# A change to a kernel

A Trainium2 kernel in Tile for eight cores. Each change is traced through the code before it is run; then its result is given, and at the end why.

## The inputs

From the reference program:

~~~python
D_MODEL = 1024
BATCH = 1
SEQ = 512
DEPTH = 1
CHUNK = 64
N_META = 16
LEAD_PAD = CHUNK - N_META
A_HEADS = 16
A_KV_HEADS = 4
A_GROUP = A_HEADS // A_KV_HEADS
A_HEAD_DIM = 64
WINDOW = 128
WINDOW_CHUNKS = WINDOW // CHUNK
G_HEADS = 8
G_DK = 128
G_DV = 128
CONV_K = 4
FFN_HIDDEN = -(-8 * D_MODEL // (3 * 256)) * 256
ALPHA = (2 * DEPTH) ** 0.25
BETA_INIT = (8 * DEPTH) ** -0.25
A_Q = A_HEADS * A_HEAD_DIM
A_KV = A_KV_HEADS * A_HEAD_DIM
G_QK = G_HEADS * G_DK
G_VW = G_HEADS * G_DV
SPLITS = (A_Q, A_KV, A_KV, G_QK, G_QK, G_VW, G_VW, G_HEADS, G_HEADS, D_MODEL, D_MODEL)
SPLIT_IDX = [int(i) for i in np.cumsum(SPLITS)[:-1]]
PROJ_WIDTH = int(sum(SPLITS))
CONV_CH = 2 * G_QK + G_VW
kernel_name = "hybrid_swa_sink_gdn_gated_merge_deepnorm"
_drawn_inputs = setup_float32
def setup_float32(seed: int = 0) -> dict:
    key = jax.random.key(0)
    ks = jax.random.split(key, 24)
    f32 = jnp.float32
    def nrm(k, shape, scale):
        return jax.random.normal(k, shape, f32) * scale
    dt = jnp.exp(jax.random.uniform(ks[9], (DEPTH, G_HEADS), f32, math.log(1e-3), math.log(1e-1)))
    return {
        'x': nrm(ks[0], (BATCH, SEQ, D_MODEL), 1.0),
        'meta': nrm(ks[1], (N_META, D_MODEL), 1.0),
        'ln_in_g': 1.0 + nrm(ks[2], (D_MODEL,), 0.02),
        'ln_in_b': nrm(ks[3], (D_MODEL,), 0.02),
        'w_in': nrm(ks[4], (DEPTH, D_MODEL, PROJ_WIDTH), D_MODEL ** -0.5),
        'b_in': nrm(ks[5], (DEPTH, PROJ_WIDTH), 0.02),
        'attn_sinks': nrm(ks[6], (DEPTH, A_HEADS), 1.0),
        'conv_w': nrm(ks[7], (DEPTH, CONV_K, CONV_CH), CONV_K ** -0.5),
        'a_log': jnp.log(jax.random.uniform(ks[8], (DEPTH, G_HEADS), f32, 1.0, 16.0)),
        'dt_bias': dt + jnp.log(-jnp.expm1(-dt)),
        'gdn_norm_g': 1.0 + nrm(ks[10], (DEPTH, G_DV), 0.02),
        'w_branch_a': nrm(ks[11], (DEPTH, A_Q, D_MODEL), BETA_INIT * A_Q ** -0.5),
        'w_branch_b': nrm(ks[12], (DEPTH, G_VW, D_MODEL), BETA_INIT * G_VW ** -0.5),
        'w_out': nrm(ks[13], (DEPTH, D_MODEL, D_MODEL), BETA_INIT * D_MODEL ** -0.5),
        'b_out': nrm(ks[14], (DEPTH, D_MODEL), 0.02),
        'ln1_g': 1.0 + nrm(ks[15], (DEPTH, D_MODEL), 0.02),
        'ln1_b': nrm(ks[16], (DEPTH, D_MODEL), 0.02),
        'w_ffn_in': nrm(ks[17], (DEPTH, D_MODEL, 2 * FFN_HIDDEN), D_MODEL ** -0.5),
        'w_ffn_out': nrm(ks[18], (DEPTH, FFN_HIDDEN, D_MODEL), BETA_INIT * FFN_HIDDEN ** -0.5),
        'ln2_g': 1.0 + nrm(ks[19], (DEPTH, D_MODEL), 0.02),
        'ln2_b': nrm(ks[20], (DEPTH, D_MODEL), 0.02),
    }
def setup_float32(seed=0):
    import zlib
    import numpy as np
    out = dict(_drawn_inputs(seed))
    spreads = {}
    factors = {'meta': 4.492,
     'ln_in_b': 2.799,
     'b_in': 8.0,
     'attn_sinks': 200.0,
     'gdn_norm_g': 27.684,
     'b_out': 3.285,
     'ln1_g': 2.746,
     'ln1_b': 2.758,
     'ln2_g': 22.744,
     'ln2_b': 23.696,
     'w_branch_a': 5.884}
    for name, (base, spread) in spreads.items():
        noise = np.random.default_rng([zlib.crc32(name.encode()), seed]).standard_normal(out[name].shape)
        drawn = base * np.exp(spread * noise) if base else spread * noise
        out[name] = __import__('jax').numpy.asarray(drawn.astype(out[name].dtype))
    for name, factor in factors.items():
        out[name] = (out[name] * factor).astype(out[name].dtype)
    return out
def setup_inputs():
    return {k: jnp.asarray(v).astype(jnp.bfloat16) for k, v in setup_float32(0).items()}
~~~

## The kernel

This version passes the check below. Parts that the changes do not touch are left out, as marked.

~~~python
from concourse import mybir
import concourse.bass as bass
BF = mybir.dt.bfloat16
F32 = mybir.dt.float32
AF = mybir.ActivationFunctionType
ALU = mybir.AluOpType
AX = mybir.AxisListType
GROUPS = [list(range(8))]
ALL = ("core_a", "core_b", "hbm")
ALPHA = 2.0 ** 0.25
NEG = -30000.0
TMP2K = {"x0", "x1", "x2", "x3", "xm", "xn", "tg", "ho", "h1", "tgf", "sgf", "y", "Pn", "PT", "wakd", "tz", "w_k", "w_v", "w_q", "w_z", "w_aq", "w_ga", "w_gb"}
BIG = {"w_branch_a", "w_branch_b", "w_out", "part", "prc", "fin"}
TMP1K = {"kTb", "vTb", "qTb", "kTth", "vTth", "qTth", "sqk", "sqq", "zs", "xo", "ma", "mb", "mg", "res", "rs2", "h1b", "yb_", "h1s", "ybs", "ybr", "P1", "P1T"}
ROT = {"Y": 4, "TT": 6, "Tn": 4}
def input_shard_spec():
    return {"w_ffn_out": (None, ALL, None)}
def kernel(tc, ins, outs):
    nc = tc.nc
    out = outs[0]
    pid = nc.partition_id()
    w_in, b_in = ins["w_in"], ins["b_in"]
    with tc.sbuf_pool(name="sb", bufs=1) as sb, tc.psum_pool(name="ps", bufs=8) as ps:
        uid = [0]
        def T(shape, dt=BF, name=None):
            uid[0] += 1
            if name in TMP2K:
                return sb.tile(shape, dt, name=f"{name}_{uid[0]}", tag="tmp2k", bufs=17)
            if name in TMP1K:
                return sb.tile(shape, dt, name=f"{name}_{uid[0]}", tag="tmp1k", bufs=12)
            if name in BIG:
                return sb.tile(shape, dt, name=f"{name}_{uid[0]}", tag="big16k", bufs=3)
            if name in ROT:
                return sb.tile(shape, dt, name=f"{name}_{uid[0]}", tag=name, bufs=ROT[name])
            return sb.tile(shape, dt, name=f"{name or 't'}_{uid[0]}")
        def P(dt=F32, name="p"):
            uid[0] += 1
            return ps.tile([128, 512 if dt == F32 else 1024], dt, name=f"{name}_{uid[0]}", tag="bank")
        V, S, G, PE = nc.vector, nc.scalar, nc.gpsimd, nc.tensor
        def mm(o, l, r, start=True, stop=True, **kw):
            return PE.matmul(o, l, r, start=start, stop=stop, **kw)
        S.preload_act_table_set("natural_log_exp_and_others")
        xt = [T([128, 1024], name=f"x{t}") for t in range(4)]
        xm = T([16, 1024], name="xm")
        for t in range(4):
            (nc.sync if t % 2 == 0 else nc.scalar).dma_start(out=xt[t][:], in_=ins["x"][0, t * 128:(t + 1) * 128, :])
        nc.sync.dma_start(out=xm[:], in_=ins["meta"][:, :])
        rows = T([48, 128], name="rows")
        G.dma_start(out=rows[0:8, :], in_=ins["ln_in_g"].rearrange("(k p) -> k p", p=128))
        G.dma_start(out=rows[8:16, :], in_=ins["ln_in_b"].rearrange("(k p) -> k p", p=128))
        G.dma_start(out=rows[16:20, :], in_=b_in[0, 1536:1536 + 4096].rearrange("(k c) -> k c", c=1024)[:, bass.ds(pid * 128, 128)])
        G.dma_start(out=rows[20:22, :], in_=b_in[0, 5648:5648 + 2048].rearrange("(k c) -> k c", c=1024)[:, bass.ds(pid * 128, 128)])
        G.dma_start(out=rows[22:23, :], in_=b_in[0:1, bass.ds(pid * 128, 128)])
        kv = pid // 2
        G.dma_start(out=rows[23:24, 0:64], in_=b_in[0:1, bass.ds(kv * 64 + 1024, 64)])
        G.dma_start(out=rows[23:24, 64:128], in_=b_in[0:1, bass.ds(kv * 64 + 1024, 64)])
        G.dma_start(out=rows[24:36, :], in_=ins["conv_w"][0].rearrange("j (k c) -> j k c", c=1024)[:, :, bass.ds(pid * 128, 128)])
        G.dma_start(out=rows[36:37, :], in_=ins["gdn_norm_g"][0:1, :])
        r1 = T([1, 512], name="r1")
        G.dma_start(out=r1[:, 0:1], in_=b_in[0:1, bass.ds(pid + 5632, 1)])
        G.dma_start(out=r1[:, 1:2], in_=b_in[0:1, bass.ds(pid + 5640, 1)])
        G.dma_start(out=r1[:, 2:3], in_=ins["dt_bias"][0:1, bass.ds(pid, 1)])
        G.dma_start(out=r1[:, 64:128], in_=b_in[0:1, bass.ds(kv * 64 + 1280, 64)])
        G.dma_start(out=r1[:, 128:256], in_=b_in[0:1, bass.ds(pid * 128 + 4608, 128)])
        alog = T([128, 1], name="alog")
        G.dma_start(out=alog[:], in_=ins["a_log"][0:1, bass.ds(pid, 1)].to_broadcast([128, 1]))
        snk = T([128, 1], name="snk")
        for hh in range(2):
            G.dma_start(out=snk[hh * 64:(hh + 1) * 64, :], in_=ins["attn_sinks"][0:1, bass.ds(pid * 2 + hh, 1)].to_broadcast([64, 1]))
        wab = T([128, 8, 2], name="wab")
        def wload(eng, col0, width=128, mult=None, name="w"):
            t_ = T([128, 8, width], name=name)
            off = (pid * 128 if mult is None else mult) + col0
            eng.dma_start(out=t_[:], in_=w_in[0, :, bass.ds(off, width)].rearrange("(k p) c -> p k c", p=128))
            return t_
        with nc.allow_non_contiguous_dma(reason="two columns"):
            nc.scalar.dma_start(out=wab[:, :, 0:1], in_=w_in[0, :, bass.ds(pid + 5632, 1)].rearrange("(k p) c -> p k c", p=128))
            nc.scalar.dma_start(out=wab[:, :, 1:2], in_=w_in[0, :, bass.ds(pid + 5640, 1)].rearrange("(k p) c -> p k c", p=128))
        w_k = wload(nc.sync, 2560, name="w_k")
        w_v = wload(nc.scalar, 3584, name="w_v")
        w_q = wload(nc.sync, 1536, name="w_q")
        w_z = wload(nc.scalar, 4608, name="w_z")
        w_aq = wload(nc.sync, 0, name="w_aq")
        w_ak = wload(nc.scalar, 1024, 64, kv * 64, name="w_ak")
        w_av = wload(nc.sync, 1280, 64, kv * 64, name="w_av")
        w_ga = wload(nc.scalar, 5648, name="w_ga")
        w_gb = wload(nc.sync, 6672, name="w_gb")
        xo = T([128, 512], name="xo")
        for hf in range(2):
            nc.scalar.dma_start(out=xo[hf * 64:(hf + 1) * 64, :], in_=ins["x"][0, bass.ds(pid * 64, 64), hf * 512:(hf + 1) * 512])
        def bload(eng, ap1, name):
            t_ = T([128, 512], name=name)
            for hf in range(2):
                eng.dma_start(out=t_[hf * 64:(hf + 1) * 64, :], in_=ap1[0:1, hf * 512:(hf + 1) * 512].to_broadcast([64, 512]))
            return t_
        lig = bload(nc.sync, ins["ln_in_g"][:].unsqueeze(0), "lig")
        lib = bload(nc.scalar, ins["ln_in_b"][:].unsqueeze(0), "lib")
        bo = bload(nc.sync, ins["b_out"], "bo")
        def wfull(eng, name):
            t_ = T([128, 8, 1024], name=name)
            for k in range(0, 8, 2):
                eng.dma_start(out=t_[:, k:k + 2, :], in_=ins[name][0, k * 128:(k + 2) * 128, :].rearrange("(k p) c -> p k c", p=128))
            return t_
        Wa = wfull(nc.sync, "w_branch_a")
        Wb = wfull(nc.scalar, "w_branch_b")
        Wo = wfull(nc.sync, "w_out")
        l1g = bload(nc.scalar, ins["ln1_g"], "l1g")
        l1b = bload(nc.scalar, ins["ln1_b"], "l1b")
        wfg = T([128, 8, 352], name="wfg")
        wfu = T([128, 8, 352], name="wfu")
        for k in range(0, 8, 4):
            nc.sync.dma_start(out=wfg[:, k:k + 4, :], in_=ins["w_ffn_in"][0, k * 128:(k + 4) * 128, bass.ds(pid * 352, 352)].rearrange("(k p) c -> p k c", p=128))
            nc.scalar.dma_start(out=wfu[:, k:k + 4, :], in_=ins["w_ffn_in"][0, k * 128:(k + 4) * 128, bass.ds(pid * 352 + 2816, 352)].rearrange("(k p) c -> p k c", p=128))
        wfo = T([128, 3, 1024], name="wfo")
        nc.sync.dma_start(out=wfo[:, 0:2, :], in_=ins["w_ffn_out"][0, 0:256, :].rearrange("(k p) c -> p k c", p=128))
        nc.scalar.dma_start(out=wfo[0:96, 2, :], in_=ins["w_ffn_out"][0, 256:352, :])
        l2g = bload(nc.scalar, ins["ln2_g"], "l2g")
        l2b = bload(nc.scalar, ins["ln2_b"], "l2b")
        onesf = T([128, 128], F32, "onesf")
        V.memset(onesf[:], 1.0)
        onesb = T([128, 128], BF, "onesb")
        V.memset(onesb[:], 1.0)
        zerob = T([128, 128], BF, "zerob")
        V.memset(zerob[:], 0.0)
        mhalf = T([128, 16], F32, "mhalf")
        V.memset(mhalf[:], -0.5)
        ident = T([128, 128], BF, "ident")
        G.affine_select(ident[:], onesb[:], pattern=[[-1, 128]], compare_op=ALU.is_equal, fill=0.0, base=0, channel_multiplier=1)
        U = T([128, 128], F32, "U")
        G.affine_select(U[:], onesf[:], pattern=[[1, 128]], compare_op=ALU.is_ge, fill=0.0, base=0, channel_multiplier=-1)
        SL = T([128, 128], F32, "SL")
        G.affine_select(SL[:], onesf[:], pattern=[[-1, 128]], compare_op=ALU.is_gt, fill=0.0, base=0, channel_multiplier=1)
        NGs = T([128, 128], BF, "NGs")
        G.affine_select(NGs[:], zerob[:], pattern=[[-1, 128]], compare_op=ALU.is_gt, fill=NEG, base=0, channel_multiplier=1)
        NGi = T([128, 128], BF, "NGi")
        G.affine_select(NGi[:], zerob[:], pattern=[[1, 128]], compare_op=ALU.is_ge, fill=NEG, base=0, channel_multiplier=-1)
        def blockdiag(b, name):
            t_ = T([128, 128], BF, name)
            n = 128 // b
            G.affine_select(t_[:].rearrange("p (a b) -> p a b", b=b), onesb[:].rearrange("p (a b) -> p a b", b=b),
                            pattern=[[-b, n], [0, b]], compare_op=ALU.is_ge, fill=0.0, base=0, channel_multiplier=1)
            G.affine_select(t_[:].rearrange("p (a b) -> p a b", b=b), t_[:].rearrange("p (a b) -> p a b", b=b),
                            pattern=[[b, n], [0, b]], compare_op=ALU.is_ge, fill=0.0, base=b - 1, channel_multiplier=-1)
            return t_
        bd = {b: blockdiag(b, f"bd{b}") for b in (8, 16, 32, 64)}
        bd[128] = onesb
        off = {}
        for b in (8, 16, 32, 64):
            off[b] = T([128, 128], BF, f"off{b}")
            V.tensor_tensor(off[b][:], bd[2 * b][:], bd[b][:], ALU.subtract)
        pairf = T([128, 128], F32, "pairf")
        V.memset(pairf[:], 0.5)
        pv = pairf[:].rearrange("p (h t) -> p h t", h=2)
        pair2 = T([128, 128], F32, "pair2")
        G.affine_select(pair2[:].rearrange("p (h t) -> p h t", h=2), pv, pattern=[[-64, 2], [-1, 64]], compare_op=ALU.is_equal, fill=0.0, base=0, channel_multiplier=1)
        pair3 = T([128, 128], F32, "pair3")
        G.affine_select(pair3[:].rearrange("p (h t) -> p h t", h=2), pv, pattern=[[64, 2], [-1, 64]], compare_op=ALU.is_equal, fill=0.0, base=-64, channel_multiplier=1)
        pair = T([128, 128], F32, "pair")
        V.tensor_tensor(pair[:], pair2[:], pair3[:], ALU.add)
        b16 = bd[16]
        sel = T([128, 4, 64], BF, "sel")
        V.memset(sel[:], 0.0)
        amod = T([128, 16], BF, "amod")
        V.tensor_reduce(amod[:], ident[:].rearrange("p (r a) -> p a r", a=16), axis=AX.X, op=ALU.max)
        for i in range(4):
            V.tensor_copy(sel[:, i, i * 16:(i + 1) * 16], amod[:])
        cmask = T([128, 8], BF, "cmask")
        V.tensor_copy(cmask[:], b16[:].rearrange("p (c m) -> p c m", m=16)[:, :, 0])
        negrow = T([1, 64], BF, "negrow")
        V.memset(negrow[:], NEG)
        pr = P(BF)
        PE.transpose(pr[:, 0:37], rows[0:37, :], ident[0:37, 0:37])
        cols = T([128, 37], F32, "cols")
        V.tensor_copy(cols[:], pr[:, 0:37])
        lg, lb = cols[:, 0:8], cols[:, 8:16]
        hb = T([128, 8], F32, "hb")
        V.tensor_scalar(hb[:, 0:2], cols[:, 20:22], 0.5, None, ALU.mult)
        V.tensor_scalar(hb[:, 2:3], cols[:, 22:23], 0.125, None, ALU.mult)
        dg = T([128, 12, 128], BF, "dg")
        for j in range(12):
            V.tensor_scalar(dg[:, j, :], ident[:], cols[:, 24 + j:25 + j], None, ALU.mult)
        hT = T([128, 8, 528], name="hT")
        def rstd_of(var, n, eps, rows_=128):
            ve = T([128, n], F32, "ve")
            V.tensor_scalar(ve[0:rows_, :], var, eps, None, ALU.add)
            r_ = T([128, n], F32, "rs")
            G.tensor_tensor(r_[0:rows_, :], ve[0:rows_, :], mhalf[0:rows_, 0:n], ALU.pow)
            return r_
        xn = []
        for t in range(5):
            src = xt[t] if t < 4 else xm
            R = 128 if t < 4 else 16
            st = T([128, 2, 6], F32, "st")
            for hf in range(2):
                V.bn_stats(st[0:R, hf, :], src[0:R, hf * 512:(hf + 1) * 512])
            mv = T([128, 2], F32, "mv")
            V.bn_aggr(mv[0:R, :], st[0:R, :, :])
            rs = rstd_of(mv[0:R, 1:2], 1, 1e-5, R)
            xn_ = T([128, 1024], BF, "xn")
            V.tensor_scalar(xn_[0:R, :], src[0:R, :], mv[0:R, 0:1], rs[0:R, :], ALU.subtract, ALU.mult)
            xn.append(xn_)
        for kp in range(4):
            pt = P(BF, "ptx")
            for kk in range(2):
                k = kp * 2 + kk
                for t in range(4):
                    PE.transpose(pt[:, kk * 512 + t * 128:kk * 512 + (t + 1) * 128], xn[t][:, k * 128:(k + 1) * 128], ident[:])
            for kk in range(2):
                k = kp * 2 + kk
                if kk == 0:
                    S.activation(hT[:, k, 16:528], pt[:, kk * 512:(kk + 1) * 512], AF.Identity, bias=lb[:, k:k + 1], scale=lg[:, k:k + 1])
                else:
                    V.tensor_scalar(hT[:, k, 16:528], pt[:, kk * 512:(kk + 1) * 512], lg[:, k:k + 1], lb[:, k:k + 1], ALU.mult, ALU.add)
        ptm = P(BF, "ptm")
        for k in range(8):
            PE.transpose(ptm[:, k * 16:(k + 1) * 16], xn[4][0:16, k * 128:(k + 1) * 128], ident[0:16, 0:16])
        tm_ = T([128, 8, 16], F32, "tm_")
        V.tensor_tensor(tm_[:], ptm[:, 0:128].rearrange("p (k m) -> p k m", m=16), lg.unsqueeze(2).to_broadcast([128, 8, 16]), ALU.mult)
        V.tensor_tensor(hT[:, :, 0:16], tm_[:], lb.unsqueeze(2).to_broadcast([128, 8, 16]), ALU.add)
        hmr = T([128, 8, 128], name="hmr")
        V.tensor_copy(hmr[:].rearrange("p k (r m) -> p k r m", m=16), hT[:, :, 0:16].unsqueeze(2).to_broadcast([128, 8, 8, 16]))
        def htok(k, t):
            return hT[:, k, 16 + t * 128:16 + (t + 1) * 128] if t < 4 else hmr[:, k, :]
        pab = P(name="pab")
        pabv = pab[:, 0:10].rearrange("p (t c) -> p t c", c=2)
        for t in range(5):
            for k in range(8):
                mm(pabv[:, t, :], htok(k, t), wab[:, k, :], start=(k == 0), stop=False)
            mm(pabv[:, t, 1:2], onesb[0:1, :], r1[:, 2:3], start=False, stop=False)
            mm(pabv[:, t, :], onesb[0:1, :], r1[:, 0:2], start=False, stop=True)
        sm = T([128, 16, 5], F32, "sm")
        V.tensor_scalar(sm[:, 0, :], pabv[:, :, 0], -1.0, 80.0, ALU.mult, ALU.min)
        S.activation(sm[:, 1, :], sm[:, 0, :], AF.Exp)
        V.tensor_scalar(sm[:, 2, :], sm[:, 1, :], 1.0, None, ALU.add)
        beta = sm[:, 3, :]
        V.reciprocal(beta, sm[:, 2, :])
        xa = sm[:, 4, :]
        V.tensor_copy(xa, pabv[:, :, 1])
        V.scalar_tensor_tensor(sm[:, 5, :], xa, -1.0, xa, ALU.mult, ALU.max)
        S.activation(sm[:, 6, :], sm[:, 5, :], AF.Exp, scale=-1.0)
        S.activation(sm[:, 7, :], sm[:, 6, :], AF.Ln, bias=1.0)
        V.scalar_tensor_tensor(sm[:, 8, :], xa, 0.0, sm[:, 7, :], ALU.max, ALU.add)
        ea = T([128, 1], F32, "ea")
        S.activation(ea[:], alog[:], AF.Exp)
        la = sm[:, 9, :]
        V.tensor_scalar(la, sm[:, 8, :], ea[:], -1.0, ALU.mult, ALU.mult)
        pg = P(name="pg")
        pgv = pg[:, 0:15].rearrange("p (a t) -> p a t", t=5)
        for a, m_ in enumerate((U, SL, onesf)):
            mm(pgv[:, a, 0:4], m_[:], la[:, 0:4])
            mm(pgv[:, a, 4:5], m_[0:16, :], la[0:16, 4:5])
        eg = T([128, 3, 5], F32, "eg")
        S.activation(eg[:], pgv, AF.Exp)
        UA = T([128, 5, 128], F32, "UA")
        for t in range(5):
            V.tensor_scalar(UA[:, t, :], U[:], la[:, t:t + 1], None, ALU.mult)
        Dm = T([128, 4, 128], BF, "Dm")
        DmT = T([128, 4, 128], BF, "DmT")
        pE, pET = P(name="pE"), P(name="pET")
        for t in range(4):
            sl = slice(t * 128, (t + 1) * 128)
            mm(pE[:, sl], UA[:, t, :], SL[:], stop=False)
            mm(pE[:, sl], ident[:], NGs[:], start=False)
            mm(pET[:, sl], SL[:], UA[:, t, :], stop=False)
            mm(pET[:, sl], ident[:], NGi[:], start=False)
        S.activation(Dm[:].rearrange("p t c -> p (t c)"), pE[:], AF.Exp)
        S.activation(DmT[:].rearrange("p t c -> p (t c)"), pET[:], AF.Exp)
        pEm = P(name="pEm")
        mm(pEm[0:16, 0:16], UA[0:16, 4, 0:16], SL[0:16, 0:16], stop=False)
        mm(pEm[0:16, 0:16], ident[0:16, 0:16], NGs[0:16, 0:16], start=False)
        Dmm = T([16, 16], BF, "Dmm")
        S.activation(Dmm[:], pEm[0:16, 0:16], AF.Exp)
        def proj_conv(w, bcol, jc, name):
            buf = T([128, 531], name=name + "b")
# ... lines 275 to 279 left out
            for k in range(8):
                mm(pm[:, 0:16], w[:, k, :], hT[:, k, 0:16], start=(k == 0), stop=(k == 7))
            V.tensor_scalar(buf[:, 3:19], pm[:, 0:16], bcol, None, ALU.add)
            S.activation(buf[:, 19:531], pj[:], AF.Identity, bias=bcol)
            pc = P(name="pc")
            for j in range(4):
# ... lines 286 to 289 left out
            th = T([128, 528], name=name + "th")
            S.activation(th[:, 0:16], pcm[:, 0:16], AF.Tanh, scale=0.5)
            S.activation(th[:, 16:528], pc[:], AF.Tanh, scale=0.5)
            o_ = T([128, 528], name=name)
            V.scalar_tensor_tensor(o_[:, 0:16], th[:, 0:16], 1.0, pcm[:, 0:16], ALU.add, ALU.mult)
            V.scalar_tensor_tensor(o_[:, 16:528], th[:, 16:528], 1.0, pc[:], ALU.add, ALU.mult)
            return o_
        kT = proj_conv(w_k, cols[:, 17:18], 1, "kT")
        vT = proj_conv(w_v, cols[:, 18:19], 2, "vT")
        qT = proj_conv(w_q, cols[:, 16:17], 0, "qT")
        def tl(a, t):
            return a[:, 16 + t * 128:16 + (t + 1) * 128]
        sqk = T([128, 528], name="sqk")
        V.tensor_tensor(sqk[:], kT[:], kT[:], ALU.mult)
        sqq = T([128, 512], name="sqq")
        V.tensor_tensor(sqq[:], qT[:, 16:528], qT[:, 16:528], ALU.mult)
        sqm = T([128, 128], name="sqm")
        V.tensor_copy(sqm[:].rearrange("p (r m) -> p r m", m=16), sqk[:, 0:16].unsqueeze(1).to_broadcast([128, 8, 16]))
        pss = P(name="pss")
        for t in range(4):
            mm(pss[:, t:t + 1], tl(sqk, t), onesb[:, 0:1])
        mm(pss[:, 4:5], sqm[:], onesb[:, 0:1])
        pG = P(name="pG")
        for t in range(4):
            mm(pG[:, t * 128:(t + 1) * 128], tl(kT, t), tl(kT, t))
        pGm = P(name="pGm")
        mm(pGm[0:16, 0:16], kT[:, 0:16], kT[:, 0:16])
        r = rstd_of(pss[:, 0:5], 5, 4e-6)
        cN, cV, cKb = sm[:, 10, :], sm[:, 11, :], sm[:, 12, :]
        V.scalar_tensor_tensor(cV, beta, 0.5, r[:], ALU.mult, ALU.mult)
        V.scalar_tensor_tensor(cN, cV, -2.0, r[:], ALU.mult, ALU.mult)
        V.tensor_tensor(cKb, cN, eg[:, 0, :], ALU.mult)
        def build_N(R, tiles, pGx, g0, Dx):
            n = len(tiles)
            Nn = T([R, n, R], name="Nn")
            for i, t in enumerate(tiles):
                V.scalar_tensor_tensor(Nn[:, i, :], pGx[0:R, g0 + i * R:g0 + (i + 1) * R], cN[0:R, t:t + 1], Dx[:, i, :], ALU.mult, ALU.mult)
            return Nn
        def inverse(R, n, Nn, top, ev):
            I_ = ident[0:R, 0:R]
            W_ = n * R
            def bc(m_):
                return m_[0:R, 0:R].unsqueeze(1).to_broadcast([R, n, R])
            def v3(p_):
                return p_[0:R, 0:W_].rearrange("p (n c) -> p n c", n=n)
            cp0, cp1 = ev
            pt_ = P(BF, "pNt")
            for i in range(n):
                PE.transpose(pt_[0:R, i * R:(i + 1) * R], Nn[:, i, :], I_)
            NT = T([R, n, R], name="NT")
            cp0(NT[:], v3(pt_))
            P1, P1T, A1T = (T([R, n, R], name=x) for x in ("P1", "P1T", "A1T"))
            V.tensor_tensor(P1[:], Nn[:], bc(bd[8]), ALU.mult)
            V.tensor_tensor(P1T[:], NT[:], bc(bd[8]), ALU.mult)
            G.tensor_tensor(A1T[:], P1T[:], bc(ident), ALU.add)
            offT = {}
            b = 8
# ... lines 347 to 351 left out
            for i in range(n):
                c = slice(i * R, (i + 1) * R)
                mm(pa[0:R, c], P1T[:, i, :], P1[:, i, :])
                mm(pb[0:R, c], P1[:, i, :], P1T[:, i, :])
            P2, P2T = T([R, n, R], name="P2"), T([R, n, R], name="P2T")
            cp0(P2[:], v3(pa))
# ... lines 358 to 365 left out
            Y, TT = T([R, n, R], name="Y"), T([R, n, R], name="TT")
# ... lines 367 to 369 left out
            while True:
# ... lines 371 to 382 left out
                TT = TT2
# ... lines 384 to 390 left out
                Y = T([R, n, R], name="Y")
                cp0(Y[:], v3(pa))
                b *= 2
        cps = lambda o_, i_: S.copy(o_, i_)
        cpv = lambda o_, i_: V.tensor_copy(o_, i_)
        groups = [(0, 1), (2, 3)]
        TTs = {}
        for gi, tiles in enumerate(groups):
            Nn = build_N(128, tiles, pG, gi * 256, Dm[:, gi * 2:gi * 2 + 2, :])
            TTs[gi] = inverse(128, 2, Nn, 64, (cpv, cps) if gi == 0 else (cps, cpv))
        NnM = build_N(16, (4,), pGm, 0, Dmm[:].unsqueeze(1))
        TTm = inverse(16, 1, NnM, 8, (cps, cpv))
        def to_nat(src, name):
            p_ = P(BF, name)
            for t in range(4):
                PE.transpose(p_[:, t * 128:(t + 1) * 128], tl(src, t), ident[:])
            PE.transpose(p_[0:16, 512:640], src[:, 0:16], ident[:])
            return p_
        def bcol(c_):
            return c_.unsqueeze(2).to_broadcast([128, 4, 128])
        def r4(p_):
            return p_[:, 0:512].rearrange("p (t c) -> p t c", t=4)
        pk = to_nat(kT, "pk")
        VK = T([128, 4, 256], name="VK")
# ... lines 415 to 417 left out
        Kdm = T([16, 128], name="Kdm")
        V.tensor_scalar(Kdm[:], pk[0:16, 512:640], eg[0:16, 1, 4:5], None, ALU.mult)
        pvv = to_nat(vT, "pv")
        V.tensor_tensor(VK[:, :, 0:128], r4(pvv), bcol(cV[:, 0:4]), ALU.mult)
        Vm = T([16, 128], name="Vm")
        V.tensor_scalar(Vm[:], pvv[0:16, 512:640], cV[0:16, 4:5], None, ALU.mult)
        pq = P(BF, "pq")
        for t in range(4):
            PE.transpose(pq[:, t * 128:(t + 1) * 128], tl(qT, t), ident[:])
        qn = T([128, 4, 128], name="qn")
        V.tensor_tensor(qn[:], r4(pq), bcol(eg[:, 0, 0:4]), ALU.mult)
# ... lines 429 to 431 left out
        AT = T([128, 4, 128], name="AT")
# ... lines 433 to 442 left out
        for t in range(4):
            p_ = P(name="puw")
            mm(p_[:, 0:256], TTs[t // 2][:, t % 2, :], VK[:, t, :])
            uw[t] = T([128, 256], name="uw")
            (cps if t % 2 else cpv)(uw[t][:], p_[:, 0:256])
            p2 = P(name="pml")
            if t < 3:
                mm(p2[:, 0:128], uw[t][:, 128:256], Kd[:, t, :])
            mm(p2[:, 128:256], qn[:, t, :], ident[:], stop=False)
            mm(p2[:, 128:256], uw[t][:, 128:256], AT[:, t, :], start=False)
            mq = T([128, 256], name="mq")
            if t < 3:
                (cpv if t % 2 else cps)(mq[:], p2[:, 0:256])
            else:
                cps(mq[:, 128:256], p2[:, 128:256])
            ML[t], QT[t] = mq[:, 0:128], mq[:, 128:256]
        pz = P(name="pz")
        for t in range(4):
            for k in range(8):
                mm(pz[:, t * 128:(t + 1) * 128], htok(k, t), w_z[:, k, :], start=(k == 0), stop=False)
            mm(pz[:, t * 128:(t + 1) * 128], onesb[0:1, :], r1[:, 128:256], start=False)
        tz = T([128, 512], name="tz")
        S.activation(tz[:], pz[:], AF.Tanh, scale=0.5)
        zs = T([128, 512], name="zs")
        V.scalar_tensor_tensor(zs[:], tz[:], 1.0, pz[:], ALU.add, ALU.mult)
        pqq = P(name="pqq")
        for t in range(4):
            mm(pqq[:, t:t + 1], sqq[:, t * 128:(t + 1) * 128], onesb[:, 0:1])
        eqc = T([128, 4], F32, "eqc")
        V.tensor_scalar(eqc[:], pqq[:, 0:4], 4e-6, 1.28e-4, ALU.add, ALU.mult)
# ... lines 473 to 475 left out
        for t in range(4):
# ... lines 477 to 479 left out
            if t < 3:
# ... lines 481 to 485 left out
                St = S2
            S.activation(junk[:], po[:, 0:128], AF.Square, accum_out=oss[:, t:t + 1])
            ve = T([128, 1], F32, "ve2")
            V.scalar_tensor_tensor(ve[:], oss[:, t:t + 1], 1.0 / 128, eqc[:, t:t + 1], ALU.mult, ALU.add)
            fr = T([128, 1], F32, "fr")
            G.tensor_tensor(fr[:], ve[:], mhalf[:, 0:1], ALU.pow)
            V.scalar_tensor_tensor(ybn[:, t, :], po[:, 0:128], fr[:], zs[:, t * 128:(t + 1) * 128], ALU.mult, ALU.mult)
        pyb = P(BF, "pyb")
        for t in range(4):
            PE.transpose(pyb[:, t * 128:(t + 1) * 128], ybn[:, t, :], ident[:])
        ybs = T([128, 8, 64], name="ybs")
        V.tensor_scalar(ybs[:].rearrange("p s c -> p (s c)"), pyb[:, 0:512], cols[:, 36:37], 0.5, ALU.mult, ALU.mult)
        paq = P(name="paq")
        for k in range(8):
            mm(paq[:], w_aq[:, k, :], hT[:, k, 16:528], start=(k == 0), stop=(k == 7))
        Qb = T([128, 8, 2, 64], name="Qb")
        V.memset(Qb[:].rearrange("p a b c -> p (a b c)"), 0.0)
        for hh in range(2):
            sl = slice(hh * 64, (hh + 1) * 64)
            S.activation(Qb[sl, :, hh, :], paq[sl, :].rearrange("p (c q) -> p c q", q=64), AF.Identity, bias=hb[sl, 2:3], scale=0.125)
        wakd = T([128, 8, 128], name="wakd")
        V.tensor_copy(wakd[:].rearrange("p k (r c) -> p k r c", r=2), w_ak[:].unsqueeze(2).to_broadcast([128, 8, 2, 64]))
        pak = P(name="pak")
        pakm = P(name="pakm")
        for k in range(8):
            mm(pak[:], wakd[:, k, :], hT[:, k, 16:528], start=(k == 0), stop=(k == 7))
        for k in range(8):
            mm(pakm[:, 0:16], wakd[:, k, :], hT[:, k, 0:16], start=(k == 0), stop=(k == 7))
        akT = T([128, 528], name="akT")
        S.activation(akT[:, 16:528], pak[:], AF.Identity, bias=cols[:, 23:24])
        V.tensor_scalar(akT[:, 0:16], pakm[:, 0:16], cols[:, 23:24], None, ALU.add)
        pav = P(name="pav")
        for c in range(8):
            cs = slice(c * 64, (c + 1) * 64)
            if c == 0:
                mm(pav[0:64, cs], onesb[0:1, 0:64], r1[:, 64:128])
                for k in range(8):
                    mm(pav[64:128, cs], hT[:, k, 16:80], w_av[:, k, :], start=(k == 0), stop=False)
# ... lines 524 to 565 left out
        Pn = T([128, 8, 128], name="Pn")
# ... lines 567 to 572 left out
        PT = T([128, 8, 128], name="PT")
# ... lines 574 to 587 left out
        for gi, w in enumerate((w_ga, w_gb)):
# ... lines 589 to 593 left out
            V.tensor_scalar(snd[:, :, gi, :], tg[:].rearrange("p (s c) -> p s c", c=64), 0.5, 0.5, ALU.mult, ALU.add)
        def xchg(dst, src, kind, pattern):
            with tc.collective(replica_groups=GROUPS, shared_outs=[dst], sems=1) as cc:
                (recv,) = cc.sems
                inc = cc.remote_dma_broadcast_einops(dst, src, remote_sem=recv, **{kind: pattern})
                cc.wait_inc(recv, inc, acquire=[dst])
        rcv = T([128, 8, 192], name="rcv")
        xchg(rcv[:], snd[:].rearrange("p s a c -> p s (a c)"), "rearrange", "R p S f -> S p R f")
        ybr = T([128, 8, 64], name="ybr")
        xchg(ybr[:], ybs[:], "rearrange", "R p S f -> S p R f")
        def ln_half(src, eps=1e-5):
            st_ = T([128, 6], F32, "sth")
            V.bn_stats(st_[:], src)
# ... lines 607 to 622 left out
        ho = T([128, 512], F32, "ho")
# ... lines 624 to 626 left out
        res = T([128, 512], name="res")
# ... lines 628 to 632 left out
        ma = T([128, 8, 64], name="ma")
        V.tensor_tensor(ma[:], pba[:].rearrange("p (a c) -> p a c", c=64), rcv[:, :, 0:64], ALU.mult)
        pbb = P(name="pbb")
        mg = T([128, 8, 64], name="mg")
        mb = T([128, 8, 64], name="mb")
# ... lines 638 to 648 left out
        h1 = T([128, 512], F32, "h1")
        V.tensor_scalar(h1[:], pmx[:], ms[:, 0:1], rr[:], ALU.subtract, ALU.mult)
        V.tensor_tensor(h1[:], h1[:], l1g[:], ALU.mult)
        h1b = T([128, 512], BF, "h1b")
# ... lines 653 to 656 left out
        h1s = T([128, 8, 64], name="h1s")
        for hf in range(2):
# ... lines 659 to 663 left out
        for f in range(3):
            R = 128 if f < 2 else 96
# ... lines 666 to 677 left out
        for i in range(4):
            for hf in range(2):
                pf = P(name="pf")
                for f in range(3):
                    R = 128 if f < 2 else 96
# ... lines 683 to 686 left out
        rs2 = T([128, 512], name="rs2")
# ... lines 688 to 697 left out
        yb_ = T([128, 512], BF, "yb_")
# ... lines 699 to 701 left out
        for hf in range(2):
# ... lines 703 to 706 left out
~~~

## The check

Each version is built for the chip and then run in the instruction-level simulator with its race detector on. The run must end, and the outputs must be finite and agree with the reference within bounds. A version can fail by a data race, a semaphore race, a deadlock, NaN or inf, wrong values, a read of memory that it has not written, or a refusal by the build. The simulator fills memory that was never written with NaN and refuses most reads of bytes that still belong to an earlier tile. Tile gives a tile its slot at its first write; tiles of one tag take their slots in the order in which the code first writes them, while other ready work may be reordered; a deadlock over slots is found when the kernel is built. The race detector takes semaphore waits and drains, with what follows from them, as order. Queue order serves between TensorE's matmuls and transposes, except in the row-tile case below; on another engine it does not order a compute instruction's write after an earlier compute instruction's read, whatever the distance. It also counts as data races, when nothing orders them, two engines on one PSUM bank and 32-partition quadrant, reads included; two matmuls from different row tiles of one tiling mode into one bank and quadrant; and two Pool instructions in which different Q7 cores both read or both write the same 16 partitions, the cores being counted from each operand's start partition. A wait on an engine's compute instruction covers its earlier compute instructions. Most reads of SBUF or PSUM bytes last written under another tensor's name are refused, padding included.

## Change 1, to the kernel above

~~~diff
--- before.py
+++ after.py
@@ -9,9 +9,9 @@
 ALL = ("core_a", "core_b", "hbm")
 ALPHA = 2.0 ** 0.25
 NEG = -30000.0
-TMP2K = {"x0", "x1", "x2", "x3", "xm", "xn", "tg", "ho", "h1", "tgf", "sgf", "y", "Pn", "PT", "wakd", "tz", "w_k", "w_v", "w_q", "w_z", "w_aq", "w_ga", "w_gb"}
+TMP2K = {"x0", "x1", "x2", "x3", "xm", "xn", "tg", "ho", "h1", "tgf", "sgf", "y", "Pn", "PT", "wakd", "tz", "w_k", "w_v", "w_q", "w_z", "w_aq", "w_ga", "w_gb", "jk"}
 BIG = {"w_branch_a", "w_branch_b", "w_out", "part", "prc", "fin"}
-TMP1K = {"kTb", "vTb", "qTb", "kTth", "vTth", "qTth", "sqk", "sqq", "zs", "xo", "ma", "mb", "mg", "res", "rs2", "h1b", "yb_", "h1s", "ybs", "ybr", "P1", "P1T"}
+TMP1K = {"kTb", "vTb", "qTb", "kTth", "vTth", "qTth", "sqk", "sqq", "zs", "xo", "ma", "mb", "mg", "res", "rs2", "h1b", "yb_", "h1s", "ybs", "ybr", "wz", "P1", "P1T"}
 ROT = {"Y": 4, "TT": 6, "Tn": 4}
 def input_shard_spec():
     return {"w_ffn_out": (None, ALL, None)}
@@ -40,92 +40,91 @@
         def mm(o, l, r, start=True, stop=True, **kw):
             return PE.matmul(o, l, r, start=start, stop=stop, **kw)
         S.preload_act_table_set("natural_log_exp_and_others")
+        onesf = T([128, 128], F32, "onesf")
+        V.memset(onesf[:], 1.0)
+        onesb = T([128, 128], BF, "onesb")
+        V.memset(onesb[:], 1.0)
+        ident = T([128, 128], BF, "ident")
+        G.affine_select(ident[:], onesb[:], pattern=[[-1, 128]], compare_op=ALU.is_equal, fill=0.0, base=0, channel_multiplier=1)
         xt = [T([128, 1024], name=f"x{t}") for t in range(4)]
         xm = T([16, 1024], name="xm")
-        for t in range(4):
-            (nc.sync if t % 2 == 0 else nc.scalar).dma_start(out=xt[t][:], in_=ins["x"][0, t * 128:(t + 1) * 128, :])
-        nc.sync.dma_start(out=xm[:], in_=ins["meta"][:, :])
         rows = T([48, 128], name="rows")
-        G.dma_start(out=rows[0:8, :], in_=ins["ln_in_g"].rearrange("(k p) -> k p", p=128))
-        G.dma_start(out=rows[8:16, :], in_=ins["ln_in_b"].rearrange("(k p) -> k p", p=128))
+        r1 = T([1, 512], name="r1")
+        kv = pid // 2
+        LD = nc.sync
+        for t in range(2):
+            LD.dma_start(out=xt[t][:], in_=ins["x"][0, t * 128:(t + 1) * 128, :])
+        S.dma_start(out=xm[:], in_=ins["meta"][:, :])
+        S.dma_start(out=rows[0:8, :], in_=ins["ln_in_g"].rearrange("(k p) -> k p", p=128))
+        S.dma_start(out=rows[8:16, :], in_=ins["ln_in_b"].rearrange("(k p) -> k p", p=128))
+        for t in range(2, 4):
+            LD.dma_start(out=xt[t][:], in_=ins["x"][0, t * 128:(t + 1) * 128, :])
         G.dma_start(out=rows[16:20, :], in_=b_in[0, 1536:1536 + 4096].rearrange("(k c) -> k c", c=1024)[:, bass.ds(pid * 128, 128)])
+        G.dma_start(out=rows[24:36, :], in_=ins["conv_w"][0].rearrange("j (k c) -> j k c", c=1024)[:, :, bass.ds(pid * 128, 128)])
         G.dma_start(out=rows[20:22, :], in_=b_in[0, 5648:5648 + 2048].rearrange("(k c) -> k c", c=1024)[:, bass.ds(pid * 128, 128)])
         G.dma_start(out=rows[22:23, :], in_=b_in[0:1, bass.ds(pid * 128, 128)])
-        kv = pid // 2
         G.dma_start(out=rows[23:24, 0:64], in_=b_in[0:1, bass.ds(kv * 64 + 1024, 64)])
         G.dma_start(out=rows[23:24, 64:128], in_=b_in[0:1, bass.ds(kv * 64 + 1024, 64)])
-        G.dma_start(out=rows[24:36, :], in_=ins["conv_w"][0].rearrange("j (k c) -> j k c", c=1024)[:, :, bass.ds(pid * 128, 128)])
-        G.dma_start(out=rows[36:37, :], in_=ins["gdn_norm_g"][0:1, :])
-        r1 = T([1, 512], name="r1")
-        G.dma_start(out=r1[:, 0:1], in_=b_in[0:1, bass.ds(pid + 5632, 1)])
-        G.dma_start(out=r1[:, 1:2], in_=b_in[0:1, bass.ds(pid + 5640, 1)])
+        S.dma_start(out=rows[36:37, :], in_=ins["gdn_norm_g"][0:1, :])
+        with nc.allow_non_contiguous_dma(reason="single values"):
+            G.dma_start(out=r1[:, 0:2].unsqueeze(2), in_=b_in[0:1, 5632:5648].rearrange("o (a c) -> o a c", c=8)[:, :, bass.ds(pid, 1)])
         G.dma_start(out=r1[:, 2:3], in_=ins["dt_bias"][0:1, bass.ds(pid, 1)])
-        G.dma_start(out=r1[:, 64:128], in_=b_in[0:1, bass.ds(kv * 64 + 1280, 64)])
-        G.dma_start(out=r1[:, 128:256], in_=b_in[0:1, bass.ds(pid * 128 + 4608, 128)])
-        alog = T([128, 1], name="alog")
-        G.dma_start(out=alog[:], in_=ins["a_log"][0:1, bass.ds(pid, 1)].to_broadcast([128, 1]))
-        snk = T([128, 1], name="snk")
-        for hh in range(2):
-            G.dma_start(out=snk[hh * 64:(hh + 1) * 64, :], in_=ins["attn_sinks"][0:1, bass.ds(pid * 2 + hh, 1)].to_broadcast([64, 1]))
+        S.dma_start(out=r1[:, 4:5], in_=ins["a_log"][0:1, bass.ds(pid, 1)])
+        S.dma_start(out=r1[:, 5:7], in_=ins["attn_sinks"][0:1, bass.ds(pid * 2, 2)])
+        S.dma_start(out=r1[:, 64:128], in_=b_in[0:1, bass.ds(kv * 64 + 1280, 64)])
+        S.dma_start(out=r1[:, 128:256], in_=b_in[0:1, bass.ds(pid * 128 + 4608, 128)])
         wab = T([128, 8, 2], name="wab")
         def wload(eng, col0, width=128, mult=None, name="w"):
             t_ = T([128, 8, width], name=name)
             off = (pid * 128 if mult is None else mult) + col0
             eng.dma_start(out=t_[:], in_=w_in[0, :, bass.ds(off, width)].rearrange("(k p) c -> p k c", p=128))
             return t_
+        w_k = wload(LD, 2560, name="w_k")
         with nc.allow_non_contiguous_dma(reason="two columns"):
-            nc.scalar.dma_start(out=wab[:, :, 0:1], in_=w_in[0, :, bass.ds(pid + 5632, 1)].rearrange("(k p) c -> p k c", p=128))
-            nc.scalar.dma_start(out=wab[:, :, 1:2], in_=w_in[0, :, bass.ds(pid + 5640, 1)].rearrange("(k p) c -> p k c", p=128))
-        w_k = wload(nc.sync, 2560, name="w_k")
-        w_v = wload(nc.scalar, 3584, name="w_v")
-        w_q = wload(nc.sync, 1536, name="w_q")
-        w_z = wload(nc.scalar, 4608, name="w_z")
-        w_aq = wload(nc.sync, 0, name="w_aq")
-        w_ak = wload(nc.scalar, 1024, 64, kv * 64, name="w_ak")
-        w_av = wload(nc.sync, 1280, 64, kv * 64, name="w_av")
-        w_ga = wload(nc.scalar, 5648, name="w_ga")
-        w_gb = wload(nc.sync, 6672, name="w_gb")
+            for i_ in range(2):
+                LD.dma_start(out=wab[:, :, i_:i_ + 1], in_=w_in[0, :, bass.ds(pid + 5632 + 8 * i_, 1)].rearrange("(k p) c -> p k c", p=128))
+        w_v = wload(LD, 3584, name="w_v")
+        w_q = wload(LD, 1536, name="w_q")
+        w_aq = wload(LD, 0, name="w_aq")
+        w_ak = wload(LD, 1024, 64, kv * 64, name="w_ak")
+        w_av = wload(LD, 1280, 64, kv * 64, name="w_av")
+        w_z = wload(LD, 4608, name="w_z")
+        w_ga = wload(LD, 5648, name="w_ga")
+        w_gb = wload(LD, 6672, name="w_gb")
         xo = T([128, 512], name="xo")
         for hf in range(2):
-            nc.scalar.dma_start(out=xo[hf * 64:(hf + 1) * 64, :], in_=ins["x"][0, bass.ds(pid * 64, 64), hf * 512:(hf + 1) * 512])
+            LD.dma_start(out=xo[hf * 64:(hf + 1) * 64, :], in_=ins["x"][0, bass.ds(pid * 64, 64), hf * 512:(hf + 1) * 512])
         def bload(eng, ap1, name):
             t_ = T([128, 512], name=name)
             for hf in range(2):
                 eng.dma_start(out=t_[hf * 64:(hf + 1) * 64, :], in_=ap1[0:1, hf * 512:(hf + 1) * 512].to_broadcast([64, 512]))
             return t_
-        lig = bload(nc.sync, ins["ln_in_g"][:].unsqueeze(0), "lig")
-        lib = bload(nc.scalar, ins["ln_in_b"][:].unsqueeze(0), "lib")
-        bo = bload(nc.sync, ins["b_out"], "bo")
+        lig = bload(LD, ins["ln_in_g"][:].unsqueeze(0), "lig")
+        lib = bload(LD, ins["ln_in_b"][:].unsqueeze(0), "lib")
+        bo = bload(LD, ins["b_out"], "bo")
         def wfull(eng, name):
             t_ = T([128, 8, 1024], name=name)
-            for k in range(0, 8, 2):
-                eng.dma_start(out=t_[:, k:k + 2, :], in_=ins[name][0, k * 128:(k + 2) * 128, :].rearrange("(k p) c -> p k c", p=128))
+            for k in range(0, 8, 4):
+                eng.dma_start(out=t_[:, k:k + 4, :], in_=ins[name][0, k * 128:(k + 4) * 128, :].rearrange("(k p) c -> p k c", p=128))
             return t_
-        Wa = wfull(nc.sync, "w_branch_a")
-        Wb = wfull(nc.scalar, "w_branch_b")
-        Wo = wfull(nc.sync, "w_out")
-        l1g = bload(nc.scalar, ins["ln1_g"], "l1g")
-        l1b = bload(nc.scalar, ins["ln1_b"], "l1b")
+        Wa = wfull(LD, "w_branch_a")
+        Wb = wfull(LD, "w_branch_b")
+        Wo = wfull(LD, "w_out")
+        l1g = bload(LD, ins["ln1_g"], "l1g")
+        l1b = bload(LD, ins["ln1_b"], "l1b")
         wfg = T([128, 8, 352], name="wfg")
         wfu = T([128, 8, 352], name="wfu")
-        for k in range(0, 8, 4):
-            nc.sync.dma_start(out=wfg[:, k:k + 4, :], in_=ins["w_ffn_in"][0, k * 128:(k + 4) * 128, bass.ds(pid * 352, 352)].rearrange("(k p) c -> p k c", p=128))
-            nc.scalar.dma_start(out=wfu[:, k:k + 4, :], in_=ins["w_ffn_in"][0, k * 128:(k + 4) * 128, bass.ds(pid * 352 + 2816, 352)].rearrange("(k p) c -> p k c", p=128))
+        for w_, o_ in ((wfg, 0), (wfu, 2816)):
+            LD.dma_start(out=w_[:], in_=ins["w_ffn_in"][0, :, bass.ds(pid * 352 + o_, 352)].rearrange("(k p) c -> p k c", p=128))
         wfo = T([128, 3, 1024], name="wfo")
-        nc.sync.dma_start(out=wfo[:, 0:2, :], in_=ins["w_ffn_out"][0, 0:256, :].rearrange("(k p) c -> p k c", p=128))
-        nc.scalar.dma_start(out=wfo[0:96, 2, :], in_=ins["w_ffn_out"][0, 256:352, :])
-        l2g = bload(nc.scalar, ins["ln2_g"], "l2g")
-        l2b = bload(nc.scalar, ins["ln2_b"], "l2b")
-        onesf = T([128, 128], F32, "onesf")
-        V.memset(onesf[:], 1.0)
-        onesb = T([128, 128], BF, "onesb")
-        V.memset(onesb[:], 1.0)
+        LD.dma_start(out=wfo[:, 0:2, :], in_=ins["w_ffn_out"][0, 0:256, :].rearrange("(k p) c -> p k c", p=128))
+        LD.dma_start(out=wfo[0:96, 2, :], in_=ins["w_ffn_out"][0, 256:352, :])
+        l2g = bload(LD, ins["ln2_g"], "l2g")
+        l2b = bload(LD, ins["ln2_b"], "l2b")
         zerob = T([128, 128], BF, "zerob")
         V.memset(zerob[:], 0.0)
         mhalf = T([128, 16], F32, "mhalf")
         V.memset(mhalf[:], -0.5)
-        ident = T([128, 128], BF, "ident")
-        G.affine_select(ident[:], onesb[:], pattern=[[-1, 128]], compare_op=ALU.is_equal, fill=0.0, base=0, channel_multiplier=1)
         U = T([128, 128], F32, "U")
         G.affine_select(U[:], onesf[:], pattern=[[1, 128]], compare_op=ALU.is_ge, fill=0.0, base=0, channel_multiplier=-1)
         SL = T([128, 128], F32, "SL")
@@ -168,14 +167,30 @@
         V.tensor_copy(cmask[:], b16[:].rearrange("p (c m) -> p c m", m=16)[:, :, 0])
         negrow = T([1, 64], BF, "negrow")
         V.memset(negrow[:], NEG)
+        warm = P(name="warm")
+        wz = T([128, 512], name="wz")
+        V.memset(wz[:], 0.0)
+        for i in range(9):
+            mm(warm[:], wz[:, 0:128], wz[:])
+        prl = P(BF)
+        PE.transpose(prl[:, 0:16], rows[0:16, :], ident[0:16, 0:16])
+        colsl = T([128, 16], F32, "colsl")
+        V.tensor_copy(colsl[:], prl[:, 0:16])
+        lg, lb = colsl[:, 0:8], colsl[:, 8:16]
         pr = P(BF)
         PE.transpose(pr[:, 0:37], rows[0:37, :], ident[0:37, 0:37])
         cols = T([128, 37], F32, "cols")
         V.tensor_copy(cols[:], pr[:, 0:37])
-        lg, lb = cols[:, 0:8], cols[:, 8:16]
         hb = T([128, 8], F32, "hb")
         V.tensor_scalar(hb[:, 0:2], cols[:, 20:22], 0.5, None, ALU.mult)
         V.tensor_scalar(hb[:, 2:3], cols[:, 22:23], 0.125, None, ALU.mult)
+        psk = P(name="psk")
+        mm(psk[:, 4:7], onesb[0:1, :], r1[:, 4:7])
+        alog = T([128, 1], F32, "alog")
+        V.tensor_copy(alog[:], psk[:, 4:5])
+        snk = T([128, 1], F32, "snk")
+        for hh in range(2):
+            V.tensor_copy(snk[hh * 64:(hh + 1) * 64, :], psk[hh * 64:(hh + 1) * 64, 5 + hh:6 + hh])
         dg = T([128, 12, 128], BF, "dg")
         for j in range(12):
             V.tensor_scalar(dg[:, j, :], ident[:], cols[:, 24 + j:25 + j], None, ALU.mult)
@@ -186,19 +201,31 @@
             r_ = T([128, n], F32, "rs")
             G.tensor_tensor(r_[0:rows_, :], ve[0:rows_, :], mhalf[0:rows_, 0:n], ALU.pow)
             return r_
-        xn = []
-        for t in range(5):
+        eps5 = T([128, 1], F32, "eps5")
+        V.memset(eps5[:], 1e-5)
+        xn = [None] * 5
+        for t in (4, 0, 1, 2, 3):
             src = xt[t] if t < 4 else xm
             R = 128 if t < 4 else 16
-            st = T([128, 2, 6], F32, "st")
-            for hf in range(2):
-                V.bn_stats(st[0:R, hf, :], src[0:R, hf * 512:(hf + 1) * 512])
             mv = T([128, 2], F32, "mv")
-            V.bn_aggr(mv[0:R, :], st[0:R, :, :])
-            rs = rstd_of(mv[0:R, 1:2], 1, 1e-5, R)
-            xn_ = T([128, 1024], BF, "xn")
-            V.tensor_scalar(xn_[0:R, :], src[0:R, :], mv[0:R, 0:1], rs[0:R, :], ALU.subtract, ALU.mult)
-            xn.append(xn_)
+            lv = T([128, 2], F32, "lv")
+            if t in (1, 3):
+                jk = T([128, 1024], BF, "jk")
+                nm = T([128, 1], F32, "nm")
+                ss = T([128, 1], F32, "ss")
+                S.activation(jk[:], src[:], AF.Copy, scale=-1.0 / 1024, accum_out=nm[:])
+                S.activation(jk[:], src[:], AF.Square, bias=nm[:], accum_out=ss[:])
+                S.activation(lv[:, 0:1], ss[:], AF.Ln, bias=eps5[:], scale=1.0 / 1024)
+                V.tensor_scalar(mv[:, 0:1], nm[:], -1.0, None, ALU.mult)
+            else:
+                st = T([128, 2, 6], F32, "st")
+                for hf in range(2):
+                    V.bn_stats(st[0:R, hf, :], src[0:R, hf * 512:(hf + 1) * 512])
+                V.bn_aggr(mv[0:R, :], st[0:R, :, :])
+                S.activation(lv[0:R, 0:1], mv[0:R, 1:2], AF.Ln, bias=eps5[0:R, :])
+            S.activation(lv[0:R, 1:2], lv[0:R, 0:1], AF.Exp, scale=-0.5)
+            xn[t] = T([128, 1024], BF, "xn")
+            V.tensor_scalar(xn[t][0:R, :], src[0:R, :], mv[0:R, 0:1], lv[0:R, 1:2], ALU.subtract, ALU.mult)
         for kp in range(4):
             pt = P(BF, "ptx")
             for kk in range(2):
~~~

### Trace

**1. The hunks.**
- Hunk 1: `jk` joins `TMP2K` (17 slots) and `wz` joins `TMP1K` (12 slots).
- Hunk 2: `onesf`, `onesb` and `ident` move to the top. Most loads go to `LD = nc.sync`, the small ones to `S` or `G`. `r1` columns 4:7 now take `a_log` and the sinks. The broadcast DMAs into `alog` and `snk` go.
- Hunk 3: `warm` bank with nine matmuls; `prl`/`colsl` give `lg, lb`; `psk` fills F32 `alog` and `snk`.
- Hunk 4: the input norm runs in order 4, 0, 1, 2, 3, with ScalarE statistics for t=1 and t=3 and Ln/Exp for the reciprocal root.

**2. Slots of `tmp2k`.** First writes are now x0, x1, xm, x2, x3 (5), then w_k, w_v, w_q, w_aq, w_z, w_ga, w_gb (12). The norm then writes xn4 (13), xn0 (14), jk (15), xn1 (16), xn2 (17), jk (18), xn3 (19). Does number 18 find a slot? xm ends with xn[4]'s `tensor_scalar` and x0 with xn[0]'s. Neither waits on anything later than itself, and the first jk ends at its `Square`. Number 19 takes x0, x1 or that jk. After these come `tz`, `wakd`, `Pn`, `PT` and `tg`, by which time x2, x3, w_k, w_v and w_q have had their printed reads (`proj_conv` is partly left out, but its three calls precede `tz`). No cycle arises here.

**3. Slots of `tmp1k`.** xo is first and lives until the residual; wz is second. Then come kTb, kTth, vTb, vTth, qTb, qTth, sqk and sqq, up to 10, then P1 and P1T to 12. wz dies at the ninth warm matmul, which needs only `V.memset(wz[:], 0.0)`. Its slot can therefore come free without waiting for kTb or any later tile of the tag, so wz closes no cycle. The slot size is the maximum, 531×2 bytes; wz needs 1024.

**4. Constants.** `ident` reads `onesb`, written by `V.memset(onesb[:], 1.0)` just above. `zerob` and `mhalf` keep their places, ahead of `NGs` and the later `rstd_of`. `bd[128] = onesb` and the `U`, `SL` selects still follow their sources. The affine select starts at partition 0 on both operands, so each Q7 core stays on its own 16 partitions.

**5. Is every byte of `rows[0:37]` written?** Rows 0:8 and 8:16 come on S; 16:20, 24:36, 20:22, 22:23 and both halves of 23 on G; 36:37 on S. That is complete. `prl` reads rows 0:16 only, with `ident[0:16, 0:16]`, into [128,16] bf16. `colsl` copies all 16 columns, and `lg, lb` are 0:8 and 8:16 as before. The `cols` indices from 16 on are unchanged.

**6. `r1`.** The merged load has destination [1,2,1]. Its source reshapes 5632:5648 into (2,8) and picks column pid: elements 5632+pid and 5640+pid, matching the two old loads. Column 2 is `dt_bias`, 4 is `a_log`, 5 and 6 are sinks 2·pid and 2·pid+1. Column 3 is not written; does anything read it? The printed reads are 0:2, 2:3, 4:7, 64:128 and 128:256. None covers it.

**7. `psk`.** `mm(psk[:, 4:7], onesb[0:1, :], r1[:, 4:7])` has K=1, M=128, N=3 and writes all partitions of three columns. The product with 1.0 is exact in fp32. `alog` copies column 4. `snk` copies column 5 for partitions 0:64 and 6 for 64:128, as the old broadcasts did. Both are now F32 with the same values. `ea` takes `alog` as an activation input, which any dtype serves. The reads of `snk` lie in left-out lines, so nothing is concluded from them.

**8. `warm`.** The output is 128×512 fp32, one 2 KiB bank, as the Trainium skill limits one matmul output. Stationary [128,128] and moving [128,512] are bf16 and fully written. Each of the nine has start true, and nobody reads the bank. `warm`, `prl`, `pr` and `psk` are four of eight banks, and each releases without needing a later bank. PE writes and V reads of one bank are ordered through the tile dependencies.

**9. ScalarE statistics, t=1 and t=3.** `Copy` with scale -1/1024 and `accum_out` sums to nm = -mean. The Trainium skill says the accumulator adds fp32 results along the free dimension, so the bf16 `jk` output does not round the sum. `Square` with `bias=nm` sums (x - mean)² over 1024 elements. Ln with scale 1/1024 and bias `eps5` gives ln(var + 1e-5), and Exp with -0.5 gives the reciprocal root. `mv[:, 0:1]` is -nm = mean, so the subtraction has the right sign. `jk` is written twice on S and never read; nm, ss and lv pass between instructions through tracked tiles, so the same-engine read-after-write receives its wait.

**10. The other tiles.** For t=4, R=16: `bn_aggr` fills `mv[0:16, :]`, Ln uses column 1 with `eps5[0:16, :]`, and Exp reads `lv[0:16, 0:1]`. Unwritten rows are not read. For t=0 and t=2, R=128. The list is filled by index, so `xn[4]` is still the meta tile and `xn[t]` token tile t. Variance is about 1 for x and 20 for meta, so Ln and Exp stay in a mild range, and their stated hundreds of ULP lie far below bf16 rounding.

**11. Loads.** The `wfull` trips are k=0 and k=4, covering 0:8. `wfg` and `wfu` take columns pid·352 and pid·352+2816 over all eight k. `wab` takes 5632+pid and 5640+pid, one column each. `wfo` rows 0:256 and 256:352 are unchanged. Every load target is the first user of its slot, with `big16k` holding exactly Wa, Wb and Wo, so the single sync queue never waits for a release. DMA completion is not ordered by the queue, but each reader waits on its tile's own DMAs.

**12. Space.** Five ve, five rs and two st tiles go from the norm. Five lv, two nm, two ss, `eps5` and `colsl` come. All are at most 64 bytes per partition, so growth is nil or slight.

**13. Weighing.** No place followed led to a fault. The riskiest new access is the second `jk` and xn[3] as numbers 18 and 19 of a 17-slot tag; the `tensor_scalar` writing `xn[t]` for t=4 and t=0 ends the reads of xm and x0 and closes it. A smaller residue is the F32 `snk` in unseen lines. The forecast is a pass.

Verdict before the run: it passes the check (chance of passing: 85 in 100).

### Result

The version passed the check.

## Why change 1 passed

A near version read memory that it had not written, or went out of bounds:

~~~text
concourse.bass_interp.WorkerFailure: Worker process crashed during simulation: 1 (exit code 1), 2 (exit code 1), 3 (exit code 1), 4 (exit code 1), 5 (exit code 1), 6 (exit code 1), 7 (exit code 1), 8 (exit code 1)
Worker 1 raised RuntimeError: Attempt to read data for sbuf tensor r1_10_120 (id: 15) accessed memory that's partially uninitialized
(The other workers' errors are in this exception's `raised`, and on stderr.)
~~~

From that version to this one:

~~~diff
--- before.py
+++ after.py
@@ -186,5 +186,5 @@
         V.tensor_scalar(hb[:, 2:3], cols[:, 22:23], 0.125, None, ALU.mult)
         psk = P(name="psk")
-        mm(psk[:, 0:8], onesb[0:1, :], r1[:, 0:8])
+        mm(psk[:, 4:7], onesb[0:1, :], r1[:, 4:7])
         alog = T([128, 1], F32, "alog")
         V.tensor_copy(alog[:], psk[:, 4:5])
~~~

The near version broke at the new read of `r1`. The printed loads write columns 0:2, then 2:3, 4:5 (`a_log`), 5:7 (the sinks), 64:128 and 128:256. Columns 3 and 7 to 63 are written by nothing printed.

The passing version reads `mm(psk[:, 4:7], onesb[0:1, :], r1[:, 4:7])`, and `S.dma_start(out=r1[:, 4:5]...` with `S.dma_start(out=r1[:, 5:7]...` fills exactly that span. The consumers then take `psk[:, 4:5]` and `psk[..., 5 + hh:6 + hh]`, that is columns 4, 5 and 6.

The near version differs only in that matmul, with `r1[:, 0:8]`. That span includes columns 3 and 7, and the message says the read of `r1_10_120` touched memory that is partially uninitialized. The name fits: `r1` is the tenth tile that `T` makes, after `onesf`, `onesb`, `ident`, four `x`, `xm` and `rows`.

The rule comes from the check and the message: for a matmul like this one, every byte of its operands must have been written, even if its product, here `psk` columns 3 and 7, is used by nobody printed.

On a chip. No chip run of this version is shown, and a pass in the simulator leaves that open.

The trace in hindsight. The forecast was right. Steps 6 and 7 decided it: step 6 found column 3 unwritten and listed every printed read, and step 7 matched columns 4:7 to their use. Step 13 ranked the second `jk` and xn[3] as riskier; the near run points to the `r1` span instead.

Step 10 is false in "their stated hundreds of ULP" for Ln and Exp: the Trainium skill states a budget of 400 for exp and gives none for ln.

The pass settles the slot order of the 17-slot tag for the build and the precision of the Ln/Exp root for this input. Step 2 leaned on the partly left-out `proj_conv`; step 7 left the unseen reads of `snk` open, and the pass settles those for the simulator.

To carry over. When several small loads are gathered into one row tile that a matmul then reads, list the written columns and check that the operand's slice holds no gap, even where the extra results are unused.
